# Hybrid two-layer trunk: gated delta-rule layer, then biased softmax attention

A Trainium2 kernel in Tile, and a series of changes to it. Each change is traced through the code, then its result is given.

The kernel streams weights in chunks of two 128-row tiles; each chunk is split into a float32r high part on ScalarE and a low part on VectorE, and TensorE forms three products per tile into PSUM. Projections run in plan order as blocks of eight chunks. Most other work (convolution, triangular inversion, delta-rule output, softmax) sits in Python generators on two lists, `bgq` and `bg2`, and `step` resumes one of them after each row tile, giving each list first turn alternately. `drain()` runs both lists until they are empty. The order in which this interleaving traces reads and writes of a shared tile fixes the dependencies; semaphores and slots are generated from it.

## The inputs

The reference program's inputs, by name, type and shape:

~~~text
x: float32 [1, 256, 2048]
norm_w: float32 [2, 2048]
a_w_in: float32 [1, 2048, 8224]
a_conv_w: float32 [1, 4, 6144]
a_a_log: float32 [1, 16]
a_dt_bias: float32 [1, 16]
a_out_norm_w: float32 [1, 128]
a_w_out: float32 [1, 2048, 2048]
b_w_in: float32 [1, 2048, 8192]
b_q_norm_w: float32 [1, 128]
b_k_norm_w: float32 [1, 128]
b_rel_bias: float32 [1, 16, 513]
b_w_out: float32 [1, 2048, 2048]
~~~

## The kernel

This version passes the check below.

~~~python
from contextlib import ExitStack
import concourse.bass as bass
import concourse.tile as tile
from concourse import mybir
from concourse._compat import with_exitstack
F32 = mybir.dt.float32
F32R = mybir.dt.float32r
BF16 = mybir.dt.bfloat16
AF = mybir.ActivationFunctionType
ALU = mybir.AluOpType
AX = mybir.AxisListType
P = 128
D = 2048
T = 256
H = 16
KT = D // P
EPS = 1e-6
NEG = -1e30
KC = 2
LOOK = 3
NWARM = 12
TIE0 = 4
TIE = 2
C_CONV = 0
C_NORM = 192
C_ONW = 224
C_QW = 225
C_KW = 226
C_DTB = 227
C_ALOG = 243
C_ALL = 259
@with_exitstack
def tile_hybrid_trunk(
    ctx: ExitStack,
    tc: tile.TileContext,
    xT: bass.AP,
    small: bass.AP,
    relb: bass.AP,
    a_w_in: bass.AP,
    a_w_out: bass.AP,
    b_w_in: bass.AP,
    b_w_out: bass.AP,
    outT: bass.AP,
):
    nc = tc.nc
    act, dve, pool, pe = nc.scalar, nc.vector, nc.gpsimd, nc.tensor
    const = ctx.enter_context(tc.tile_pool(name="const", bufs=1))
    big = ctx.enter_context(tc.tile_pool(name="big", bufs=1))
    wst = ctx.enter_context(tc.tile_pool(name="wst", bufs=3))
    work = ctx.enter_context(tc.tile_pool(name="work", bufs=2))
    tiny = ctx.enter_context(tc.tile_pool(name="tiny", bufs=2))
    psp = ctx.enter_context(tc.tile_pool(name="psp", bufs=2, space=bass.MemoryType.PSUM))
    pss = ctx.enter_context(tc.tile_pool(name="pss", bufs=4, space=bass.MemoryType.PSUM))
    def ps_small():
        return pss.tile([P, 512], F32, name="pss", tag="pss")
    def wk(tag, bufs=None):
        return work.tile([P, 4, T], F32, name=tag, tag=tag, bufs=bufs)
    def slot(tag, kb, dt=F32):
        return big.tile([P, kb * 256], dt, name=tag, tag=tag)
    sm = const.tile([P, C_ALL], F32, name="sm")
    x_sb = slot("gh", 16).rearrange("p (k t) -> p k t", k=KT)
    xv = xT.rearrange("(k p) t -> p k t", p=P)
    abm = slot("kT", 16)
    wab = abm[:, 0:512].rearrange("p (j c) -> p j c", j=KT)
    warm = abm[:, 2048:2304].bitcast(BF16)
    dve.memset(warm, 0.0)
    ps = ps_small()
    for _ in range(NWARM):
        pe.matmul(ps, lhsT=warm[:, :P], rhs=warm, start=True, stop=True)
    ident = const.tile([P, P], F32, name="ident")
    pool.memset(ident, 0.0)
    pool.affine_select(out=ident, in_=ident, compare_op=ALU.not_equal, fill=1.0, base=0,
                       pattern=[[-1, P]], channel_multiplier=1)
    lt_f = abm[:, 1024:1024 + P]
    pool.memset(lt_f, 1.0)
    pool.affine_select(out=lt_f, in_=lt_f, compare_op=ALU.is_ge, fill=0.0, base=0,
                       pattern=[[1, P]], channel_multiplier=-1)
    gt_f = abm[:, 1024 + P:1024 + 2 * P]
    pool.memset(gt_f, 1.0)
    pool.affine_select(out=gt_f, in_=gt_f, compare_op=ALU.is_gt, fill=0.0, base=0,
                       pattern=[[-1, P]], channel_multiplier=1)
    ones_f = const.tile([P, P], F32, name="ones_f")
    pool.memset(ones_f, 1.0)
    nhalf = const.tile([P, 16], F32, name="nhalf")
    pool.memset(nhalf, -0.5)
    gt_r = const.tile([P, P], F32R, name="gt_r")
    ones_r = const.tile([P, P], F32R, name="ones_r")
    def rsqrt(dst, src, scale, bias):
        n = src.shape[-1]
        t = tiny.tile([P, n], F32, name="rs_t", tag="rs_t")
        pool.tensor_scalar(out=t, in0=src, scalar1=scale, scalar2=bias, op0=ALU.mult, op1=ALU.add)
        pool.tensor_tensor(out=dst, in0=t, in1=nhalf[:, :n], op=ALU.pow)
    def conv_w(i, tap):
        c = C_CONV + 4 * i + tap
        return sm[:, c:c + 1]
    def norm_w(layer, kt):
        c = C_NORM + 16 * layer + kt
        return sm[:, c:c + 1]
    CPB = KT // KC
    plan = []
    for col in [512 * i for i in (0, 1, 2, 3, 4, 5, 6, 7, 12, 13, 14, 8, 9, 10, 11, 15)]:
        plan += [(a_w_in, col, c) for c in range(CPB)]
    CUT = (3 * CPB) // 4
    def cut_plan(w, col):
        p = []
        for c0, c1 in ((0, CUT), (CUT, CPB)):
            for j in range(2):
                p += [(w, col + 512 * j, c) for c in range(c0, c1)]
        for j in (2, 3):
            p += [(w, col + 512 * j, c) for c in range(CPB)]
        return p
    plan += cut_plan(a_w_out, 0)
    plan += cut_plan(b_w_in, 6144)
    for gi in range(4):
        plan += [(b_w_in, 4096 + 512 * gi, c) for c in range(CPB)]
    for gi in range(4):
        for col in (2048, 0):
            plan += [(b_w_in, col + 512 * gi, c) for c in range(CPB)]
    plan += cut_plan(b_w_out, 0)
    fetched, state = {}, {"next": 0, "use": 0}
    def fetch():
        i = state["next"]
        state["next"] += 1
        w, col, c = plan[i]
        if i < 8:
            ks = slice(2 * i, 2 * i + 2)
            if i >= TIE0:
                pool.tensor_copy(out=x_sb[0:1, 2 * i, 0:1], in_=state[i - TIE][0:1, 0, 0:1])
            nc.sync.dma_start(out=x_sb[:, ks], in_=xv[:, ks])
        elif i == 9:
            pool.tensor_copy(out=wab[0:1, 0, 0:1], in_=state[i - 1][0:1, 0, 0:1])
            nc.sync.dma_start(out=wab, in_=a_w_in.rearrange("(j p) c -> p j c", p=P)[:, :, 8192:8224])
        if i == 0:
            nc.sync.dma_start(out=sm, in_=small)
        wt = wst.tile([P, KC, 512], F32, name="wt", tag="wt", bufs=4)
        hi = wst.tile([P, KC, 512], F32R, name="whi", tag="whi")
        lo = wst.tile([P, KC, 512], F32R, name="wlo", tag="wlo")
        n = KC if i else 1
        for j in range(0, KC, n):
            js = slice(j, j + n)
            nc.sync.dma_start(out=wt[:, js], in_=w.rearrange("(j p) c -> p j c", p=P)[:, c * KC + j:c * KC + j + n,
                                                                                 col:col + 512])
            act.copy(out=hi[:, js], in_=wt[:, js])
            dve.tensor_tensor(out=lo[:, js], in0=wt[:, js], in1=hi[:, js].bitcast(F32), op=ALU.subtract)
        fetched[i], state[i] = (hi, lo), wt
    bgq, bg2 = [], []
    def advance(lane):
        while lane:
            if next(lane[0], None) is not None:
                return True
            lane.pop(0)
        return False
    turn = [0]
    def step(n=1):
        for _ in range(n):
            lanes = (bgq, bg2) if turn[0] else (bg2, bgq)
            turn[0] ^= 1
            for lane in lanes:
                if advance(lane):
                    break
    def drain():
        while bgq or bg2:
            step()
    def features(ps, s, j, kt, hi, lo, xh, xl):
        fs = slice(s * P, (s + 1) * P)
        pe.matmul(ps, lhsT=hi[:, j, fs], rhs=xh[:, kt, :], start=(kt == 0 and s % 2 == 0), stop=False,
                  skip_group_check=True)
        pe.matmul(ps, lhsT=hi[:, j, fs], rhs=xl[:, kt, :], start=False, stop=False, skip_group_check=True)
        pe.matmul(ps, lhsT=lo[:, j, fs], rhs=xh[:, kt, :], start=False, stop=(kt == KT - 1), skip_group_check=True)
    def tokens(ps, t, j, kt, hi, lo, xh, xl):
        ts_ = slice(t * P, (t + 1) * P)
        pe.matmul(ps, lhsT=xh[:, kt, ts_], rhs=hi[:, j, :], start=(kt == 0), stop=False)
        pe.matmul(ps, lhsT=xh[:, kt, ts_], rhs=lo[:, j, :], start=False, stop=False)
        pe.matmul(ps, lhsT=xl[:, kt, ts_], rhs=hi[:, j, :], start=False, stop=(kt == KT - 1))
    def chunk(kind, ps, xh, xl, rate=1, pre=None):
        i = state["use"]
        state["use"] += 1
        while state["next"] < min(i + 1 + LOOK, len(plan)):
            fetch()
        hi, lo = fetched.pop(i)
        ks = [plan[i][2] * KC + j for j in range(KC)]
        if i == len(plan) - 1:
            for b in range(2):
                for s in (2 * b, 2 * b + 1):
                    for j in range(KC):
                        features(ps[b][:, (s % 2) * T:(s % 2 + 1) * T], s, j, ks[j], hi, lo, xh, xl)
                out_part(b, ps[b])
            return
        for j, kt in enumerate(ks):
            if pre is not None:
                pre(kt)
            for s in range(4 if kind == "features" else 2):
                if isinstance(ps, list):
                    features(ps[s // 2][:, (s % 2) * T:(s % 2 + 1) * T], s, j, kt, hi, lo, xh, xl)
                else:
                    (features if kind == "features" else tokens)(ps[:, s, :], s, j, kt, hi, lo, xh, xl)
            step(rate)
    def acc(kind):
        shape = [P, 4, T] if kind == "features" else [P, 2, 512]
        return psp.tile(shape, F32, name="psp", tag="psp")
    def block(kind, xh, xl, rate=1, pre=None):
        ps = acc(kind)
        for _ in range(CPB):
            chunk(kind, ps, xh, xl, rate, pre)
        return ps
    def split(src, kt, layer, xh, xl):
        act.activation(out=xh[:, kt, :], in_=src, func=AF.Copy, scale=norm_w(layer, kt))
        dve.scalar_tensor_tensor(out=xl[:, kt, :], in0=src, scalar=norm_w(layer, kt),
                                 in1=xh[:, kt, :].bitcast(F32), op0=ALU.mult, op1=ALU.subtract)
    def split_tiles():
        return (slot("xh", 16, F32R).rearrange("p (k t) -> p k t", k=KT),
                slot("xl", 16, F32R).rearrange("p (k t) -> p k t", k=KT))
    def squares4(src, dst):
        sq = wk("raw", 1)
        for i in range(4):
            act.activation(out=sq[:, i, :], in_=src[:, i, :], func=AF.Square)
        for i in range(2):
            dve.tensor_tensor(out=sq[:, i, :], in0=sq[:, i, :], in1=sq[:, i + 2, :], op=ALU.add)
        dve.tensor_tensor(out=dst, in0=sq[:, 0, :], in1=sq[:, 1, :], op=ALU.add)
    def row_scales(part, name):
        col = work.tile([P, T], F32, name="gt", tag="gt")
        dve.reduce_sum(out=col, in_=part.rearrange("p k t -> p t k"), axis=AX.X)
        ps = ps_small()
        for t in range(2):
            pe.matmul(ps[:, t:t + 1], lhsT=col[:, t * P:(t + 1) * P], rhs=ones_f[:, 0:1], start=True, stop=True)
        ss = const.tile([P, 2], F32, name="ss_" + name)
        dve.tensor_copy(out=ss, in_=ps[:, :2])
        r = const.tile([P, 2], F32, name=name)
        rsqrt(r, ss, 1.0 / D, EPS)
        rB = const.tile([P, T], F32, name="rB", tag="rB")
        ps = ps_small()
        for t in range(2):
            dg = work.tile([P, P], F32, name="dg", tag="dg", bufs=1)
            dve.tensor_scalar(out=dg, in0=ident, scalar1=r[:, t:t + 1], scalar2=None, op0=ALU.mult)
            pe.matmul(ps[:, t * P:(t + 1) * P], lhsT=ones_f, rhs=dg, start=True, stop=True)
        dve.tensor_copy(out=rB, in_=ps[:, :T])
        return r, rB, ss
    xh, xl = split_tiles()
    scales = {}
    def x_stats():
        part = wk("cv")
        for j in range(4):
            squares4(x_sb[:, 4 * j:4 * j + 4, :], part[:, j, :])
            yield 1
        scales["x"] = row_scales(part, "rx")
        yield 1
    def ht(name, dt=F32):
        return const.tile([P, H, 2], dt, name=name)
    beta, g_r, gl_r = ht("beta"), ht("g_r", F32R), ht("gl_r", F32R)
    dl = slot("dl", 48).rearrange("p (h k c) -> p h k c", h=H, k=2)
    dec = dl[:, :, 1, :]
    def dl_work(k):
        return dl[:, 4 * k:4 * k + 4, 0, :].rearrange("p h (b d) -> p h b d", d=P)[:, :, 0::2, :]
    def decays():
        act.copy(out=gt_r, in_=gt_f)
        act.copy(out=ones_r, in_=ones_f)
        abr = slot("gl", 16, F32R)[:, :KT * 64 + 64]
        abv = abr[:, :KT * 64].rearrange("p (j a c) -> p j a c", a=2, c=32)
        act.copy(out=abr[:, KT * 64:], in_=ident[:, :64])
        act.copy(out=abv[:, :, 0, :], in_=wab)
        dve.tensor_tensor(out=abv[:, :, 1, :], in0=wab, in1=abv[:, :, 0, :].bitcast(F32), op=ALU.subtract)
        yield 1
        yield 1
        ps = ps_small()
        for kt in range(KT):
            fs = slice(kt * 64, kt * 64 + P)
            pe.matmul(ps[:, :T], lhsT=abr[:, fs], rhs=xh[:, kt, :], start=(kt == 0), stop=False)
            pe.matmul(ps[:, :T], lhsT=abr[:, fs], rhs=xl[:, kt, :], start=False, stop=(kt == KT - 1))
            if kt % 4 == 3:
                yield 1
        abT = abm[0:64, 1280:1280 + T]
        dve.tensor_copy(out=abT, in_=ps[0:64, :T])
        yield 1
        ps = ps_small()
        for t in range(2):
            pe.transpose(ps[:, t * 64:(t + 1) * 64], abT[:, t * P:(t + 1) * P], ident[:64, :64])
        ab = abm[:, 1536:1600].rearrange("p (c t) -> p c t", t=2)
        abp = abm[:, 1856:1984].rearrange("p (t a c) -> p c t a", t=2, a=2)
        dve.tensor_copy(out=abm[:, 1856:1984], in_=ps[:, :P])
        dve.tensor_tensor(out=ab, in0=abp[:, :, :, 0], in1=abp[:, :, :, 1], op=ALU.add)
        rx = scales["x"][0]
        for t in range(2):
            dve.tensor_scalar(out=ab[:, :, t], in0=ab[:, :, t], scalar1=rx[:, t:t + 1],
                              scalar2=None, op0=ALU.mult)
        y, ay, e, z, w2, q, eb = (abm[:, 1600 + 32 * i:1632 + 32 * i].rearrange("p (h t) -> p h t", t=2)
                                  for i in range(7))
        dve.tensor_tensor(out=y, in0=ab[:, 0:16, :],
                          in1=sm[:, C_DTB:C_DTB + H].unsqueeze(2).broadcast_to([P, H, 2]), op=ALU.add)
        dve.scalar_tensor_tensor(out=ay, in0=y, scalar=-1.0, in1=y, op0=ALU.mult, op1=ALU.max)
        nea = abm[:, 1840:1856]
        act.activation(out=nea, in_=sm[:, C_ALOG:C_ALOG + H], func=AF.Exp)
        act.activation(out=e, in_=ay, func=AF.Exp, scale=-1.0)
        act.activation(out=eb, in_=ab[:, 16:32, :], func=AF.Exp, scale=-1.0)
        yield 1
        dve.tensor_scalar(out=z, in0=e, scalar1=2.0, scalar2=None, op0=ALU.add)
        dve.reciprocal(out=z, in_=z)
        dve.tensor_tensor(out=z, in0=z, in1=e, op=ALU.mult)
        dve.tensor_tensor(out=w2, in0=z, in1=z, op=ALU.mult)
        dve.tensor_scalar(out=q, in0=w2, scalar1=1.0 / 17.0, scalar2=None, op0=ALU.mult)
        for n in (15, 13, 11, 9, 7, 5, 3):
            dve.scalar_tensor_tensor(out=q, in0=q, scalar=1.0 / n, in1=w2, op0=ALU.add, op1=ALU.mult)
        dve.scalar_tensor_tensor(out=q, in0=q, scalar=1.0, in1=z, op0=ALU.add, op1=ALU.mult)
        dve.tensor_scalar(out=y, in0=y, scalar1=0.0, scalar2=None, op0=ALU.max)
        dve.scalar_tensor_tensor(out=q, in0=q, scalar=2.0, in1=y, op0=ALU.mult, op1=ALU.add)
        dve.scalar_tensor_tensor(out=q, in0=q, scalar=-1.0, in1=nea.unsqueeze(2).broadcast_to([P, H, 2]),
                                 op0=ALU.mult, op1=ALU.mult)
        dve.tensor_copy(out=g_r, in_=q)
        dve.tensor_tensor(out=gl_r, in0=q, in1=g_r.bitcast(F32), op=ALU.subtract)
        yield 1
        dve.tensor_scalar(out=eb, in0=eb, scalar1=1.0, scalar2=None, op0=ALU.add)
        dve.reciprocal(out=beta, in_=eb)
        rbuf = slot("tt", 16, F32R).rearrange("p (b k c) -> p b k c", b=2, k=4)
        def rhs(gi):
            for half in range(2):
                for part, src in ((0, g_r), (1, gl_r)):
                    (pool if part else dve).tensor_tensor(
                        out=rbuf[:, gi % 2, 2 * half + part, :].rearrange("p (h c) -> p h c", h=4),
                        in0=lt_f.unsqueeze(1).broadcast_to([P, 4, P]),
                        in1=src[:, 4 * gi:4 * gi + 4, half].bitcast(F32).unsqueeze(2).broadcast_to([P, 4, P]),
                        op=ALU.mult)
        rhs(0)
        yield 1
        rhs(1)
        yield 1
        for gi in range(4):
            hs = slice(4 * gi, 4 * gi + 4)
            ps3 = [ps_small() for _ in range(3)]
            for dst, lhs, half in ((ps3[0], gt_r, 0), (ps3[1], ones_r, 1), (ps3[2], gt_r, 1)):
                for part in range(2):
                    pe.matmul(dst, lhsT=lhs, rhs=rbuf[:, gi % 2, 2 * half + part, :],
                              start=(part == 0), stop=(part == 1))
            v0 = ps3[0].rearrange("p (h c) -> p h c", h=4)
            tail = tiny.tile([P, 4], F32, name="tail", tag="tail")
            dve.tensor_copy(out=tail, in_=v0[:, :, P - 1])
            act.activation(out=dec[:, hs, 0:128], in_=v0, func=AF.Exp)
            act.activation(out=dec[:, hs, 256:384], in_=ps3[2].rearrange("p (h c) -> p h c", h=4), func=AF.Exp)
            for i in range(4):
                act.activation(out=dec[:, 4 * gi + i, 128:256], in_=ps3[1][:, i * P:(i + 1) * P], func=AF.Exp,
                               bias=tail[:, i:i + 1])
            yield 1
            if gi < 2:
                rhs(gi + 2)
            yield 1
            for c in (0, 256):
                dve.tensor_tensor(out=dec[:, hs, c:c + 128], in0=dec[:, hs, c:c + 128],
                                  in1=lt_f.unsqueeze(1).broadcast_to([P, 4, P]), op=ALU.mult)
            yield 1
    def conv(ps, i0):
        raw = wk("raw", 1)
        dve.tensor_tensor(out=raw, in0=ps, in1=scales["x"][1].unsqueeze(1).broadcast_to([P, 4, T]), op=ALU.mult)
        cv = wk("cv")
        yield cv
        for i in range(4):
            act.activation(out=cv[:, i, :], in_=raw[:, i, :], func=AF.Copy, scale=conv_w(i0 + i, 3))
            for s in (1, 2, 3):
                dve.scalar_tensor_tensor(out=cv[:, i, s:], in0=raw[:, i, :T - s], scalar=conv_w(i0 + i, 3 - s),
                                         in1=cv[:, i, s:], op0=ALU.mult, op1=ALU.add)
            if i % 2:
                yield cv
    ssq = ht("ssq")
    qmem = {}
    def q_conv(gi, ps):
        for cv in conv(ps, 4 * gi):
            yield 1
        qmem[gi] = cv
    def q_rest(gi):
        if gi == 0:
            qmem["q"] = slot("gh", 16).rearrange("p (h t) -> p h t", h=H)
        q = qmem["q"][:, 4 * gi:4 * gi + 4, :]
        act.activation(out=q, in_=qmem[gi], func=AF.Silu)
        yield 1
        sq = wk("raw", 1).rearrange("p h t -> p (h t)")
        for p in range(2):
            ps = ps_small()
            for i in range(2):
                for t in range(2):
                    pe.transpose(ps[:, i * T + t * P:i * T + (t + 1) * P],
                                 q[:, 2 * p + i, t * P:(t + 1) * P], ident)
            act.activation(out=sq[:, p * 512:(p + 1) * 512], in_=ps, func=AF.Square)
            yield 1
        dve.reduce_sum(out=ssq[:, 4 * gi:4 * gi + 4, :], in_=sq.rearrange("p (h t d) -> p h t d", h=4, t=2),
                       axis=AX.X)
        yield 1
    ssk, rk, nbr, epq = ht("ssk"), ht("rk"), ht("nbr"), ht("epq")
    lmem = {}
    def k_small(gi, ps):
        for cv in conv(ps, 16 + 4 * gi):
            yield 1
        kq = slot("kT" if gi % 2 else "gl", 16, F32R).rearrange("p (a h c) -> p a h c", a=2, h=4)
        q = qmem["q"][:, 4 * gi:4 * gi + 4, :]
        act.activation(out=cv, in_=cv, func=AF.Silu)
        act.copy(out=kq[:, 0, :, T:2 * T], in_=q)
        dve.tensor_tensor(out=kq[:, 1, :, T:2 * T], in0=q, in1=kq[:, 0, :, T:2 * T].bitcast(F32), op=ALU.subtract)
        yield 1
        act.copy(out=kq[:, 0, :, 0:T], in_=cv)
        dve.tensor_tensor(out=kq[:, 1, :, 0:T], in0=cv, in1=kq[:, 0, :, 0:T].bitcast(F32), op=ALU.subtract)
        yield 1
        yield 1
        def products(i):
            h = 4 * gi + i
            ps0, ps1 = ps_small(), ps_small()
            for dst, c in ((ps0, 0), (ps1[:, :T], P)):
                for n, (a, b) in enumerate(((0, 0), (0, 1), (1, 0))):
                    rhs = kq[:, b, i, :]
                    if c:
                        rhs = rhs.rearrange("p (k t) -> p k t", k=2)[:, :, P:2 * P]
                    pe.matmul(dst, lhsT=kq[:, a, i, c:c + P], rhs=rhs, start=(n == 0), stop=(n == 2))
            for src, c in ((ps0, slice(0, T)), (ps1[:, :T], slice(T, T + P))):
                n = c.stop - c.start
                dve.tensor_tensor(out=dl[:, h, :, c], in0=src.rearrange("p (k c) -> p k c", k=2),
                                  in1=dec[:, h, c].unsqueeze(1).broadcast_to([P, 2, n]), op=ALU.mult)
        def squares(i):
            h = 4 * gi + i
            for t in range(2):
                junk = work.tile([P, P], F32, name="dg", tag="dg", bufs=1)
                dve.tensor_tensor_reduce(out=junk, in0=dl[:, h, 0, t * T:t * T + P], in1=ident, scale=1.0, scalar=0.0,
                                         op0=ALU.mult, op1=ALU.add, accum_out=ssk[:, h, t:t + 1])
        for i in range(5):
            if i < 4:
                products(i)
            if i > 0:
                squares(i - 1)
            yield 1
        hs = slice(4 * gi, 4 * gi + 4)
        kk = ssk[:, hs, :]
        pool.tensor_scalar(out=kk, in0=kk, scalar1=EPS, scalar2=None, op0=ALU.add)
        pool.tensor_tensor(out=rk[:, hs, :], in0=kk, in1=nhalf[:, :8].rearrange("p (h t) -> p h t", t=2), op=ALU.pow)
        dve.reciprocal(out=kk, in_=kk)
        pool.tensor_tensor(out=rk[:, hs, :], in0=rk[:, hs, :], in1=beta[:, hs, :], op=ALU.mult)
        dve.scalar_tensor_tensor(out=nbr[:, hs, :], in0=kk, scalar=-1.0, in1=beta[:, hs, :], op0=ALU.mult, op1=ALU.mult)
    tmem = {}
    def inversion():
        m1 = slot("gh", 16).rearrange("p (k a b) -> p k a b", k=4, a=32)
        m2 = slot("gl", 16)
        tt = slot("tt", 16).rearrange("p (a c) -> p a c", c=P)
        tmem["tt"] = tt
        stg, lb, xb, tmp = (m1[:, i] for i in range(4))
        xr = m2[:, 0:1024].rearrange("p (a b) -> p a b", b=32)
        xt = m2[:, 1024:2048].rearrange("p (a b) -> p a b", b=32)
        t64 = m2[:, 2048:4096].rearrange("p (a b) -> p a b", b=64)
        for b in range(4):
            pr = slice(32 * b, 32 * b + 32)
            for t in range(2):
                act.copy(
                    out=stg[pr].rearrange("p (h t) c -> p h t c", t=2)[:, :, t, :],
                    in_=dl[pr, :, 0, T * t + 32 * b:T * t + 32 * b + 32])
            yield 1
        xbf = xb.rearrange("p a b -> p (a b)")
        pool.memset(xbf, 0.0)
        pool.memset(xbf[:, 0:1024:33], 1.0)
        pool.memset(tt, 0.0)
        pool.memset(t64[0:32, :, 32:64], 0.0)
        yield 1
        dve.transpose(out=lb, in_=stg.rearrange("p a c -> p c a"))
        nbrT = const.tile([P, 32], F32, name="nbrT")
        nbr_f = nbr.rearrange("p h t -> p (h t)")
        dve.transpose(out=nbrT, in_=nbr_f)
        yield 1
        dve.tensor_tensor(out=lb, in0=lb, in1=nbrT.unsqueeze(2).broadcast_to([P, 32, 32]), op=ALU.mult)
        yield 1
        for s in range(31):
            n, m = 31 - s, s + 1
            l_s = lb[:, s + 1:, s].unsqueeze(2).broadcast_to([P, n, m])
            x_s = xb[:, s, 0:m].unsqueeze(1).broadcast_to([P, n, m])
            dve.tensor_tensor(out=tmp[:, :n, :m], in0=l_s, in1=x_s, op=ALU.mult)
            dve.tensor_tensor(out=xb[:, s + 1:, 0:m], in0=xb[:, s + 1:, 0:m], in1=tmp[:, :n, :m], op=ALU.add)
            yield 1
        dve.transpose(out=xt.rearrange("p a c -> p c a"), in_=xb)
        yield 1
        dve.transpose(out=xr.rearrange("p a j -> p j a"), in_=xb.rearrange("p c j -> p j c"))
        yield 1
        v1 = m1[:, 0]
        def diag(hh, r0, c0, n):
            c0 += T * (hh % 2)
            return dl[r0:r0 + n, hh // 2, 0, c0:c0 + n]
        for q0 in range(0, 32, 16):
            ps = ps_small()
            for i in range(16):
                for b in (0, 2):
                    r, c = 32 * b, 32 * b + 32
                    pe.matmul(ps[c:c + 32, i * 32:(i + 1) * 32], lhsT=diag(q0 + i, r, c, 32),
                              rhs=xr[r:r + 32, q0 + i, :], start=True, stop=True, tile_position=(r, c))
            for c in (32, 96):
                dve.tensor_tensor(out=v1[c:c + 32, q0:q0 + 16, :],
                                  in0=ps[c:c + 32].rearrange("p (a b) -> p a b", b=32),
                                  in1=nbr_f[c:c + 32, q0:q0 + 16].unsqueeze(2).broadcast_to([32, 16, 32]),
                                  op=ALU.mult)
            yield 1
            for b in (2 * (q0 // 16), 2 * (q0 // 16) + 1):
                pr = slice(32 * b, 32 * b + 32)
                (pool.tensor_copy if b % 2 else act.copy)(out=tt[pr, :, 32 * b:32 * b + 32], in_=xt[pr])
                if b < 2:
                    act.copy(out=t64[pr, :, 32 * b:32 * b + 32], in_=xr[pr])
                yield 1
        for q0 in range(0, 32, 16):
            ps, ps2 = ps_small(), ps_small()
            for i in range(16):
                hh = q0 + i
                for b in (0, 2):
                    r, c = 32 * b, 32 * b + 32
                    pe.matmul(ps[r:r + 32, i * 32:(i + 1) * 32], lhsT=v1[c:c + 32, hh, :],
                              rhs=xt[c:c + 32, hh, :], start=True, stop=True, tile_position=(c, r))
                pe.matmul(ps2[32:64, i * 32:(i + 1) * 32], lhsT=xt[32:64, hh, :], rhs=v1[32:64, hh, :],
                          start=True, stop=True, tile_position=(32, 32))
            for r in (0, 64):
                act.copy(out=tt[r:r + 32, q0:q0 + 16, r + 32:r + 64],
                         in_=ps[r:r + 32].rearrange("p (a b) -> p a b", b=32))
            act.copy(out=t64[32:64, q0:q0 + 16, 0:32], in_=ps2[32:64].rearrange("p (a b) -> p a b", b=32))
            yield 1
            yield 1
        v2 = m1[64:128].rearrange("p k a b -> p (k a b)")[:, 0:2048].rearrange("p (a b) -> p a b", b=64)
        for q0 in range(0, 32, 8):
            ps = ps_small()
            for i in range(8):
                pe.matmul(ps[64:128, i * 64:(i + 1) * 64], lhsT=diag(q0 + i, 0, 64, 64), rhs=t64[0:64, q0 + i, :],
                          start=True, stop=True, tile_position=(0, 64))
            dve.tensor_tensor(out=v2[:, q0:q0 + 8, :], in0=ps[64:128].rearrange("p (a b) -> p a b", b=64),
                              in1=nbr_f[64:128, q0:q0 + 8].unsqueeze(2).broadcast_to([64, 8, 64]), op=ALU.mult)
            yield 1
        for q0 in range(0, 32, 8):
            ps = ps_small()
            for i in range(8):
                pe.matmul(ps[0:64, i * 64:(i + 1) * 64], lhsT=v2[:, q0 + i, :], rhs=tt[64:128, q0 + i, 64:128],
                          start=True, stop=True, tile_position=(64, 0))
            act.copy(out=tt[0:64, q0:q0 + 8, 64:128], in_=ps[0:64].rearrange("p (a b) -> p a b", b=64))
            yield 1
        pool.tensor_scalar(out=epq, in0=ssq, scalar1=EPS, scalar2=EPS * P, op0=ALU.add, op1=ALU.mult)
    zmem = {}
    def za_small(gi, ps):
        if gi == 0:
            zmem["z"] = slot("kT", 16).rearrange("p (t d) -> p t d", t=2)
        for t in range(2):
            act.activation(out=zmem["z"][:, t, 512 * gi:512 * (gi + 1)], in_=ps[:, t, :], func=AF.Silu,
                           scale=scales["x"][0][:, t:t + 1])
        yield 1
        if gi == 3:
            yield 1
            on = dl_work(2)
            for t in range(2):
                dve.tensor_tensor(out=on[:, :, t, :], in0=on[:, :, t, :],
                                  in1=zmem["z"][:, t, 1536:].rearrange("p (h d) -> p h d", d=P), op=ALU.mult)
            yield 1
            yield from gated(3)
    gmem = {}
    def v_small(gi, ps):
        for cv in conv(ps, 32 + 4 * gi):
            yield 1
        if gi == 0:
            gmem["h"] = slot("gh", 16, F32R).rearrange("p (h t) -> p h t", h=H)
            gmem["l"] = slot("gl", 16, F32R).rearrange("p (h t) -> p h t", h=H)
        vb, vs, on, sq = (dl_work(k) for k in range(4))
        tt, l01, z = tmem["tt"], dl[:, :, 0, P:2 * P], zmem["z"]
        h0 = 4 * gi
        act.activation(out=cv, in_=cv, func=AF.Silu)
        yield 1
        yield 1
        for p in range(2):
            ps = ps_small()
            for i in range(2):
                for t in range(2):
                    pe.transpose(ps[:, i * T + t * P:i * T + (t + 1) * P],
                                 cv[:, 2 * p + i, t * P:(t + 1) * P], ident)
            dve.tensor_tensor(out=vb[:, 2 * p:2 * p + 2], in0=ps.rearrange("p (h t d) -> p h t d", h=2, t=2),
                              in1=rk[:, h0 + 2 * p:h0 + 2 * p + 2, :].unsqueeze(3).broadcast_to([P, 2, 2, P]),
                              op=ALU.mult)
        yield 1
        for t in range(2):
            ps = ps_small()
            for i in range(4):
                pe.matmul(ps[:, i * P:(i + 1) * P], lhsT=tt[:, 2 * (h0 + i) + t, :], rhs=vb[:, i, t, :],
                          start=True, stop=True)
            act.copy(out=vs[:, :, t, :], in_=ps.rearrange("p (h d) -> p h d", d=P))
            yield 1
            if t == 0:
                ps = ps_small()
                for i in range(4):
                    pe.matmul(ps[:, i * P:(i + 1) * P], lhsT=l01[:, h0 + i, :], rhs=vs[:, i, 0, :],
                              start=True, stop=True)
                for i in range(4):
                    dve.scalar_tensor_tensor(out=vb[:, i, 1, :], in0=ps[:, i * P:(i + 1) * P],
                                             scalar=nbr[:, h0 + i, 1:2], in1=vb[:, i, 1, :],
                                             op0=ALU.mult, op1=ALU.add)
                yield 1
        bg2.append(v_back(gi))
    def v_back(gi):
        vb, vs, on, sq = (dl_work(k) for k in range(4))
        z, h0 = zmem["z"], 4 * gi
        po = [ps_small(), ps_small()]
        for p in range(2):
            for i in (2 * p, 2 * p + 1):
                a, o = dec[:, h0 + i, :], po[p][:, (i % 2) * T:(i % 2 + 1) * T]
                pe.matmul(o[:, 0:P], lhsT=a[:, 0:P], rhs=vs[:, i, 0, :], start=True, stop=True)
                pe.matmul(o[:, P:T], lhsT=a[:, P:T], rhs=vs[:, i, 0, :], start=True, stop=False)
                pe.matmul(o[:, P:T], lhsT=a[:, T:T + P], rhs=vs[:, i, 1, :], start=False, stop=True)
            act.activation(out=sq[:, 2 * p:2 * p + 2], in_=po[p].rearrange("p (h t d) -> p h t d", h=2, t=2),
                           func=AF.Square)
        yield 1
        so = tiny.tile([P, 4, 2], F32, name="so", tag="so")
        ro = tiny.tile([P, 4, 2], F32, name="ro", tag="ro")
        dve.reduce_sum(out=so, in_=sq, axis=AX.X)
        dve.scalar_tensor_tensor(out=so, in0=so, scalar=1.0 / P, in1=epq[:, h0:h0 + 4, :],
                                 op0=ALU.mult, op1=ALU.add)
        pool.tensor_tensor(out=ro, in0=so, in1=nhalf[:, :8].rearrange("p (h t) -> p h t", t=2), op=ALU.pow)
        yield 1
        yield 1
        if gi == 3:
            for p in range(2):
                dve.tensor_tensor(out=on[:, 2 * p:2 * p + 2], in0=po[p].rearrange("p (h t d) -> p h t d", h=2, t=2),
                                  in1=ro[:, 2 * p:2 * p + 2, :].unsqueeze(3).broadcast_to([P, 2, 2, P]), op=ALU.mult)
            yield 1
            return
        for i in range(4):
            for t in range(2):
                c = (i % 2) * T + t * P
                dve.scalar_tensor_tensor(out=on[:, i, t, :], in0=po[i // 2][:, c:c + P], scalar=ro[:, i, t:t + 1],
                                         in1=z[:, t, (h0 + i) * P:(h0 + i + 1) * P], op0=ALU.mult, op1=ALU.mult)
        yield 1
        yield 1
        yield from gated(gi)
    def gated(gi):
        on, h0 = dl_work(2), 4 * gi
        for p in range(2):
            ps = ps_small()
            for i in range(2):
                for t in range(2):
                    pe.transpose(ps[:, i * T + t * P:i * T + (t + 1) * P], on[:, 2 * p + i, t, :], ident)
            hs = slice(h0 + 2 * p, h0 + 2 * p + 2)
            gh, gl = (gmem[k][:, hs, :].rearrange("p h t -> p (h t)") for k in "hl")
            act.activation(out=gh, in_=ps, func=AF.Copy, scale=sm[:, C_ONW:C_ONW + 1])
            dve.scalar_tensor_tensor(out=gl, in0=ps, scalar=sm[:, C_ONW:C_ONW + 1], in1=gh.bitcast(F32),
                                     op0=ALU.mult, op1=ALU.subtract)
        yield 1
    def x_split(kt):
        split(x_sb[:, kt, :], kt, 0, xh, xl)
    for gi in range(4):
        ps = block("features", xh, xl, pre=x_split if gi == 0 else None)
        if gi == 0:
            bgq.append(x_stats())
        bgq.append(q_conv(gi, ps))
        if gi == 0:
            bgq.append(decays())
        else:
            if gi == 1:
                bgq.append(q_rest(0))
            bgq.append(q_rest(gi))
    for gi in range(4):
        ps = block("features", xh, xl)
        bgq.append(k_small(gi, ps))
    for gi in range(3):
        ps = block("tokens", xh, xl)
        if gi == 0:
            drain()
        bgq.append(za_small(gi, ps))
        if gi == 0:
            bgq.append(inversion())
    for gi in range(4):
        ps = block("features", xh, xl)
        if gi == 0:
            drain()
        bgq.append(v_small(gi, ps))
    bgq.append(za_small(3, block("tokens", xh, xl)))
    hmem = {}
    def ha_small(j, ps):
        if j == 0:
            m = slot("dl", 48)
            hmem["m"] = m
            hmem["h"] = m[:, :2 * D].rearrange("p (k t) -> p k t", k=KT)
            hmem["x"] = split_tiles()
            hmem["s"] = m[:, 8192:9216].rearrange("p (j t) -> p j t", j=4)
        (xh, xl), h = hmem["x"], hmem["h"][:, 4 * j:4 * j + 4, :]
        nc.gpsimd.dma_start(out=h, in_=xv[:, 4 * j:4 * j + 4, :])
        yield 1
        if j < 2:
            dve.tensor_copy(out=hmem["h"][0:1, 4 * j + 8, 0:1], in_=ps[0:1, 0, 0:1])
        yield 1
        dve.tensor_tensor(out=h, in0=ps, in1=h, op=ALU.add)
        yield 1
        for i in range(4):
            split(h[:, i, :], 4 * j + i, 1, xh, xl)
            yield 1
        squares4(h, hmem["s"][:, j, :])
        yield 1
    bmem = {}
    def b_setup():
        scales["h"] = row_scales(hmem["s"], "rh")
        ssh2 = scales["h"][2]
        uh = const.tile([P, 2], F32, name="uh")
        pool.tensor_scalar(out=uh, in0=ssh2, scalar1=1.0 / D, scalar2=EPS, op0=ALU.mult, op1=ALU.add)
        pool.tensor_scalar(out=uh, in0=uh, scalar1=EPS, scalar2=None, op0=ALU.mult)
        wqk = const.tile([P, 1], F32, name="wqk")
        pool.tensor_scalar(out=wqk, in0=sm[:, C_QW:C_QW + 1], scalar1=sm[:, C_KW:C_KW + 1],
                           scalar2=float(P) ** -0.5, op0=ALU.mult, op1=ALU.mult)
        bias = hmem["m"][:, 2 * D:4 * D].rearrange("p (h k) -> p h k", h=H)
        bmem.update(uh=uh, wqk=wqk, bias=bias,
                    z=slot("tt", 16).rearrange("p (h t) -> p h t", h=H))
        yield 1
    def a_done(j, ps):
        bgq.append(ha_small(j, ps))
    pa = [acc("features") for _ in range(2)]
    first = True
    for n in (CUT, CPB - CUT):
        for j in range(2):
            if n != CUT and j == 0:
                drain()
            for _ in range(n):
                if first:
                    first = False
                    while "h" not in gmem:
                        step()
                chunk("features", pa[j], gmem["h"], gmem["l"], 2)
            if n != CUT:
                a_done(j, pa[j])
    for j in (2, 3):
        a_done(j, block("features", gmem["h"], gmem["l"]))
    bgq.append(b_setup())
    def zb_small(gi, ps):
        z = bmem["z"][:, 4 * gi:4 * gi + 4, :]
        dve.tensor_tensor(out=z, in0=ps, in1=scales["h"][1].unsqueeze(1).broadcast_to([P, 4, T]), op=ALU.mult)
        bias, hs = bmem["bias"], slice(4 * gi, 4 * gi + 4)
        dve.tensor_copy(out=bias[0:1, 4 * gi, 0:1], in_=z[0:1, 0, 0:1])
        nc.gpsimd.dma_start(out=bias[:, hs, :], in_=relb[:, hs, :])
        pool.memset(bias[0:64, hs, 192:256], NEG)
        yield 1
        act.activation(out=z, in_=z, func=AF.Silu)
        yield 1
    while "x" not in hmem:
        step()
    xh, xl = hmem["x"]
    pb = [acc("features") for _ in range(2)]
    for n in (CUT, CPB - CUT):
        for j in range(2):
            if n != CUT and j == 0:
                drain()
            for _ in range(n):
                chunk("features", pb[j], xh, xl)
            if n != CUT:
                bgq.append(zb_small(j, pb[j]))
    for j in (2, 3):
        bgq.append(zb_small(j, block("features", xh, xl)))
    def vb_small(gi, ps):
        if gi == 0:
            bmem["v"] = slot("kT", 16).rearrange("p (t d) -> p t d", t=2)
        for t in range(2):
            act.activation(out=bmem["v"][:, t, 512 * gi:512 * (gi + 1)], in_=ps[:, t, :], func=AF.Copy,
                           scale=scales["h"][0][:, t:t + 1])
        yield 1
    for gi in range(4):
        bgq.append(vb_small(gi, block("tokens", xh, xl)))
    def qk_norm(ps, scale, dst):
        ssn = tiny.tile([P, 2, 4], F32, name="ssn", tag="so")
        rn = tiny.tile([P, 2, 4], F32, name="rn", tag="ro")
        sq = wk("cv").rearrange("p h t -> p (h t)")
        act.activation(out=sq, in_=ps.rearrange("p t d -> p (t d)"), func=AF.Square)
        yield 1
        yield 1
        dve.reduce_sum(out=ssn, in_=sq.rearrange("p (t h d) -> p t h d", t=2, d=P), axis=AX.X)
        for t in range(2):
            pool.tensor_scalar(out=ssn[:, t, :], in0=ssn[:, t, :], scalar1=1.0 / P, scalar2=bmem["uh"][:, t:t + 1],
                               op0=ALU.mult, op1=ALU.add)
        pool.tensor_tensor(out=rn, in0=ssn, in1=nhalf[:, :8].rearrange("p (t h) -> p t h", t=2), op=ALU.pow)
        yield 1
        yield 1
        n = wk("cv").rearrange("p h t -> p (h t)").rearrange("p (t d) -> p t d", t=2)
        for t in range(2):
            dve.tensor_tensor(out=n[:, t, :].rearrange("p (h d) -> p h d", d=P),
                              in0=ps[:, t, :].rearrange("p (h d) -> p h d", d=P),
                              in1=rn[:, t, :].unsqueeze(2).broadcast_to([P, 4, P]), op=ALU.mult)
        yield 1
        yield 1
        for p in range(2):
            pt = ps_small()
            for i in range(2):
                c = (2 * p + i) * P
                for t in range(2):
                    pe.transpose(pt[:, i * T + t * P:i * T + (t + 1) * P], n[:, t, c:c + P], ident)
            d = dst[:, 2 * p:2 * p + 2, :].rearrange("p h t -> p (h t)")
            if scale is None:
                act.copy(out=d, in_=pt)
            else:
                act.activation(out=d, in_=pt, func=AF.Copy, scale=scale)
            yield 1
    def attend(gi, qn, kn):
        if gi == 0:
            gmem["h"] = slot("gh", 16, F32R).rearrange("p (h t) -> p h t", h=H)
            gmem["l"] = slot("gl", 16, F32R).rearrange("p (h t) -> p h t", h=H)
        st = {}
        def scores(i):
            h = 4 * gi + i
            bias = bmem["bias"]
            ps = ps_small()
            pe.matmul(ps[:, 0:128], lhsT=qn[:, i, 0:128], rhs=kn[:, i, 0:128], start=True, stop=True)
            pe.matmul(ps[:, 128:384], lhsT=qn[:, i, 128:256], rhs=kn[:, i, :], start=True, stop=True)
            if i == 0:
                st["s"] = wk("raw", 1).rearrange("p h t -> p (h t)")
            s = st["s"][:, 384 * (i % 2):384 * (i % 2 + 1)]
            mx = tiny.tile([P, 2], F32, name="mx", tag="mx")
            sums = tiny.tile([P, 2], F32, name="sums", tag="sums")
            parts = ((0, 128, bias[:, h, 128:256]), (128, 384, bias[:, h, :]))
            for t, (a, b, bi) in enumerate(parts):
                dve.tensor_tensor_reduce(out=s[:, a:b], in0=ps[:, a:b], in1=bi, scale=1.0, scalar=-3e38,
                                         op0=ALU.add, op1=ALU.max, accum_out=mx[:, t:t + 1])
            dve.tensor_scalar(out=mx, in0=mx, scalar1=-1.0, scalar2=None, op0=ALU.mult)
            for t, (a, b, _) in enumerate(parts):
                act.activation(out=s[:, a:b], in_=s[:, a:b], func=AF.Exp, bias=mx[:, t:t + 1],
                               accum_out=sums[:, t:t + 1])
            st[i] = (s, sums)
        def weights(i):
            s, sums = st[i]
            dve.reciprocal(out=sums, in_=sums)
            for t, (a, b) in enumerate(((0, 128), (128, 384))):
                dve.tensor_scalar(out=s[:, a:b], in0=s[:, a:b], scalar1=sums[:, t:t + 1], scalar2=None, op0=ALU.mult)
        def turned(i):
            s, _ = st[i]
            ps = ps_small()
            for a in (0, 128, 256):
                pe.transpose(ps[:, a:a + P], s[:, a:a + P], ident)
            pT = work.tile([P, 384], F32, name="pT", tag="pT")
            act.copy(out=pT, in_=ps[:, :384])
            st[i] = pT
        def values(i):
            h = 4 * gi + i
            pT, v = st.pop(i), bmem["v"]
            vs = slice(h * P, (h + 1) * P)
            ps = ps_small()
            pe.matmul(ps[:, 0:256], lhsT=v[:, 0, vs], rhs=pT[:, 0:256], start=True, stop=False)
            pe.matmul(ps[:, 128:256], lhsT=v[:, 1, vs], rhs=pT[:, 256:384], start=False, stop=True)
            gt = work.tile([P, T], F32, name="gt", tag="gt")
            dve.tensor_tensor(out=gt, in0=ps[:, :T], in1=bmem["z"][:, h, :], op=ALU.mult)
            act.copy(out=gmem["h"][:, h, :], in_=gt)
            dve.tensor_tensor(out=gmem["l"][:, h, :], in0=gt, in1=gmem["h"][:, h, :].bitcast(F32), op=ALU.subtract)
        stages = (scores, weights, turned, values)
        for n in range(4 + len(stages) - 1):
            for k in reversed(range(len(stages))):
                if 0 <= n - k < 4:
                    stages[k](n - k)
            yield 1
    for gi in range(4):
        c = 1024 * (gi % 2)
        psk = block("tokens", xh, xl)
        if gi == 0:
            drain()
        kn, qn = (hmem["m"][:, b + c:b + c + 1024].rearrange("p (h t) -> p h t", h=4) for b in (8192, 10240))
        bgq.append(qk_norm(psk, bmem["wqk"][:, 0:1], kn))
        psq = block("tokens", xh, xl)
        bgq.append(qk_norm(psq, None, qn))
        bgq.append(attend(gi, qn, kn))
    ov = outT.rearrange("(k p) t -> p k t", p=P)
    h_r = hmem["h"]
    def out_part(b, ps):
        o4 = wk("cv")
        for i in range(2):
            k = 12 + 2 * b + i
            dve.tensor_tensor(out=o4[:, i, :], in0=ps[:, i * T:(i + 1) * T], in1=h_r[:, k, :], op=ALU.add)
            nc.sync.dma_start(out=ov[:, k, :], in_=o4[:, i, :])
    def out_small(j, ps):
        ks = slice(4 * j, 4 * j + 4)
        o4 = wk("cv")
        dve.tensor_tensor(out=o4, in0=ps, in1=h_r[:, ks], op=ALU.add)
        nc.sync.dma_start(out=ov[:, ks], in_=o4)
        yield 1
    po = [acc("features") for _ in range(2)]
    for n in (CUT, CPB - CUT):
        for j in range(2):
            if n != CUT and j == 0:
                drain()
            for _ in range(n):
                chunk("features", po[j], gmem["h"], gmem["l"])
            if n != CUT:
                bgq.append(out_small(j, po[j]))
    bgq.append(out_small(2, block("features", gmem["h"], gmem["l"])))
    ps = [ps_small(), ps_small()]
    for _ in range(CPB):
        chunk("features", ps, gmem["h"], gmem["l"])
def kernel(x, norm_w, a_w_in, a_conv_w, a_a_log, a_dt_bias, a_out_norm_w, a_w_out,
           b_w_in, b_q_norm_w, b_k_norm_w, b_rel_bias, b_w_out):
    import numpy as np
    import concourse.bacc as _bacc
    import concourse.tile as _tile
    from concourse import mybir as _mybir
    from concourse.bass_utils import run_bass_kernel_spmd as _run
    a = {k: np.asarray(v) for k, v in dict(
        x=x, norm_w=norm_w, a_w_in=a_w_in, a_conv_w=a_conv_w, a_a_log=a_a_log, a_dt_bias=a_dt_bias,
        a_out_norm_w=a_out_norm_w, a_w_out=a_w_out, b_w_in=b_w_in, b_q_norm_w=b_q_norm_w,
        b_k_norm_w=b_k_norm_w, b_rel_bias=b_rel_bias, b_w_out=b_w_out).items()}
    small = np.concatenate([
        a["a_conv_w"][0].reshape(4, 48, P).transpose(2, 1, 0).reshape(P, 192),
        a["norm_w"].reshape(2, KT, P).transpose(2, 0, 1).reshape(P, 32),
        a["a_out_norm_w"].reshape(P, 1), a["b_q_norm_w"].reshape(P, 1), a["b_k_norm_w"].reshape(P, 1),
        np.broadcast_to(a["a_dt_bias"].reshape(1, H), (P, H)),
        np.broadcast_to(a["a_a_log"].reshape(1, H), (P, H)),
    ], axis=1)
    rev = a["b_rel_bias"][0][:, ::-1]
    win = np.lib.stride_tricks.sliding_window_view(rev, T, axis=1)[:, 1:P + 1][:, ::-1]
    feeds = {
        "xT": a["x"][0].T, "small": small, "relb": win.transpose(1, 0, 2),
        "a_w_in": a["a_w_in"][0], "a_w_out": a["a_w_out"][0],
        "b_w_in": a["b_w_in"][0], "b_w_out": a["b_w_out"][0],
    }
    nc = _bacc.Bacc("TRN2", target_bir_lowering=False, num_devices=1)
    arrays, args = {}, []
    for name, v in feeds.items():
        v = np.ascontiguousarray(v)
        arrays[f"in_{name}_dram"] = v
        args.append(nc.dram_tensor(f"in_{name}_dram", v.shape, _mybir.dt.from_np(v.dtype), kind="ExternalInput").ap())
    args.append(nc.dram_tensor("out_0_dram", (D, T), F32, kind="ExternalOutput").ap())
    with _tile.TileContext(nc, schedule_with_timeline_sim=True) as tc:
        tile_hybrid_trunk(tc, *args)
    r = _run(nc, [arrays], core_ids=[0])
    return np.ascontiguousarray(r.results[0]["out_0_dram"].T).reshape(1, T, D)
~~~

## The check

Each version is built for the chip and then run in the instruction-level simulator with its race detector on. The run must end, and the outputs must be finite and agree with the reference within bounds. A version can fail by a data race (a PSUM bank conflict among them), a semaphore race, a deadlock, NaN or inf, wrong values, a read of memory that it has not written, or a refusal by the build. The simulator fills memory that was never written with NaN and refuses most reads of bytes that still belong to an earlier tile. Tile gives a tile its slot at its first write; tiles of one tag take their slots in the order in which the code first writes them, while other ready work may be reordered; a deadlock over slots is found when the kernel is built.

## Change 1, to the kernel above

~~~diff
--- before.py
+++ after.py
@@ -161,9 +161,9 @@
     def drain():
         while bgq or bg2:
             step()
-    def features(ps, s, j, kt, hi, lo, xh, xl):
+    def features(ps, s, j, kt, hi, lo, xh, xl, alone=False):
         fs = slice(s * P, (s + 1) * P)
-        pe.matmul(ps, lhsT=hi[:, j, fs], rhs=xh[:, kt, :], start=(kt == 0 and s % 2 == 0), stop=False,
+        pe.matmul(ps, lhsT=hi[:, j, fs], rhs=xh[:, kt, :], start=(kt == 0 and (alone or s % 2 == 0)), stop=False,
                   skip_group_check=True)
         pe.matmul(ps, lhsT=hi[:, j, fs], rhs=xl[:, kt, :], start=False, stop=False, skip_group_check=True)
         pe.matmul(ps, lhsT=lo[:, j, fs], rhs=xh[:, kt, :], start=False, stop=(kt == KT - 1), skip_group_check=True)
@@ -180,18 +180,17 @@
         hi, lo = fetched.pop(i)
         ks = [plan[i][2] * KC + j for j in range(KC)]
         if i == len(plan) - 1:
-            for b in range(2):
-                for s in (2 * b, 2 * b + 1):
-                    for j in range(KC):
-                        features(ps[b][:, (s % 2) * T:(s % 2 + 1) * T], s, j, ks[j], hi, lo, xh, xl)
-                out_part(b, ps[b])
+            for s in range(4):
+                for j in range(KC):
+                    features(ps[s][:, :T], s, j, ks[j], hi, lo, xh, xl, True)
+                out_part(s, ps[s])
             return
         for j, kt in enumerate(ks):
             if pre is not None:
                 pre(kt)
             for s in range(4 if kind == "features" else 2):
                 if isinstance(ps, list):
-                    features(ps[s // 2][:, (s % 2) * T:(s % 2 + 1) * T], s, j, kt, hi, lo, xh, xl)
+                    features(ps[s][:, :T], s, j, kt, hi, lo, xh, xl, True)
                 else:
                     (features if kind == "features" else tokens)(ps[:, s, :], s, j, kt, hi, lo, xh, xl)
             step(rate)
@@ -355,8 +354,7 @@
             for s in (1, 2, 3):
                 dve.scalar_tensor_tensor(out=cv[:, i, s:], in0=raw[:, i, :T - s], scalar=conv_w(i0 + i, 3 - s),
                                          in1=cv[:, i, s:], op0=ALU.mult, op1=ALU.add)
-            if i % 2:
-                yield cv
+            yield cv
     ssq = ht("ssq")
     qmem = {}
     def q_conv(gi, ps):
@@ -541,7 +539,12 @@
                                   in1=zmem["z"][:, t, 1536:].rearrange("p (h d) -> p h d", d=P), op=ALU.mult)
             yield 1
             yield from gated(3)
-    gmem = {}
+    gmem = {"done": 0}
+    def ready(mem):
+        def pre(kt):
+            while mem["done"] <= kt:
+                step()
+        return pre
     def v_small(gi, ps):
         for cv in conv(ps, 32 + 4 * gi):
             yield 1
@@ -629,6 +632,7 @@
             act.activation(out=gh, in_=ps, func=AF.Copy, scale=sm[:, C_ONW:C_ONW + 1])
             dve.scalar_tensor_tensor(out=gl, in0=ps, scalar=sm[:, C_ONW:C_ONW + 1], in1=gh.bitcast(F32),
                                      op0=ALU.mult, op1=ALU.subtract)
+        gmem["done"] = h0 + 4
         yield 1
     def x_split(kt):
         split(x_sb[:, kt, :], kt, 0, xh, xl)
@@ -667,6 +671,7 @@
             hmem["h"] = m[:, :2 * D].rearrange("p (k t) -> p k t", k=KT)
             hmem["x"] = split_tiles()
             hmem["s"] = m[:, 8192:9216].rearrange("p (j t) -> p j t", j=4)
+            hmem["done"] = 0
         (xh, xl), h = hmem["x"], hmem["h"][:, 4 * j:4 * j + 4, :]
         nc.gpsimd.dma_start(out=h, in_=xv[:, 4 * j:4 * j + 4, :])
         yield 1
@@ -677,6 +682,7 @@
         yield 1
         for i in range(4):
             split(h[:, i, :], 4 * j + i, 1, xh, xl)
+            hmem["done"] = 4 * j + i + 1
             yield 1
         squares4(h, hmem["s"][:, j, :])
         yield 1
@@ -697,17 +703,12 @@
     def a_done(j, ps):
         bgq.append(ha_small(j, ps))
     pa = [acc("features") for _ in range(2)]
-    first = True
     for n in (CUT, CPB - CUT):
         for j in range(2):
             if n != CUT and j == 0:
                 drain()
             for _ in range(n):
-                if first:
-                    first = False
-                    while "h" not in gmem:
-                        step()
-                chunk("features", pa[j], gmem["h"], gmem["l"], 2)
+                chunk("features", pa[j], gmem["h"], gmem["l"], 2, ready(gmem))
             if n != CUT:
                 a_done(j, pa[j])
     for j in (2, 3):
@@ -732,7 +733,7 @@
             if n != CUT and j == 0:
                 drain()
             for _ in range(n):
-                chunk("features", pb[j], xh, xl)
+                chunk("features", pb[j], xh, xl, 1, ready(hmem))
             if n != CUT:
                 bgq.append(zb_small(j, pb[j]))
     for j in (2, 3):
@@ -783,6 +784,7 @@
         if gi == 0:
             gmem["h"] = slot("gh", 16, F32R).rearrange("p (h t) -> p h t", h=H)
             gmem["l"] = slot("gl", 16, F32R).rearrange("p (h t) -> p h t", h=H)
+            gmem["done"] = 0
         st = {}
         def scores(i):
             h = 4 * gi + i
@@ -828,6 +830,7 @@
             dve.tensor_tensor(out=gt, in0=ps[:, :T], in1=bmem["z"][:, h, :], op=ALU.mult)
             act.copy(out=gmem["h"][:, h, :], in_=gt)
             dve.tensor_tensor(out=gmem["l"][:, h, :], in0=gt, in1=gmem["h"][:, h, :].bitcast(F32), op=ALU.subtract)
+            gmem["done"] = h + 1
         stages = (scores, weights, turned, values)
         for n in range(4 + len(stages) - 1):
             for k in reversed(range(len(stages))):
@@ -846,12 +849,10 @@
         bgq.append(attend(gi, qn, kn))
     ov = outT.rearrange("(k p) t -> p k t", p=P)
     h_r = hmem["h"]
-    def out_part(b, ps):
-        o4 = wk("cv")
-        for i in range(2):
-            k = 12 + 2 * b + i
-            dve.tensor_tensor(out=o4[:, i, :], in0=ps[:, i * T:(i + 1) * T], in1=h_r[:, k, :], op=ALU.add)
-            nc.sync.dma_start(out=ov[:, k, :], in_=o4[:, i, :])
+    def out_part(s, ps):
+        o = last_out[:, s, :]
+        dve.tensor_tensor(out=o, in0=ps[:, :T], in1=h_r[:, 12 + s, :], op=ALU.add)
+        nc.sync.dma_start(out=ov[:, 12 + s, :], in_=o)
     def out_small(j, ps):
         ks = slice(4 * j, 4 * j + 4)
         o4 = wk("cv")
@@ -864,11 +865,12 @@
             if n != CUT and j == 0:
                 drain()
             for _ in range(n):
-                chunk("features", po[j], gmem["h"], gmem["l"])
+                chunk("features", po[j], gmem["h"], gmem["l"], 1, ready(gmem))
             if n != CUT:
                 bgq.append(out_small(j, po[j]))
     bgq.append(out_small(2, block("features", gmem["h"], gmem["l"])))
-    ps = [ps_small(), ps_small()]
+    ps = [ps_small() for _ in range(4)]
+    last_out = wk("cv")
     for _ in range(CPB):
         chunk("features", ps, gmem["h"], gmem["l"])
 def kernel(x, norm_w, a_w_in, a_conv_w, a_a_log, a_dt_bias, a_out_norm_w, a_w_out,
~~~

This change gives the last output block four `ps_small` tiles, makes `conv` yield after every group, and gates three split projections with `ready` on `done` counters. Two things are to be checked: whether `v_back(3)` writes `on` before `za_small(3)` multiplies it in place, and whether each of the four `pss` tiles gets a slot and accumulates its own feature group from a cleared start.

A `block` gives 16 steps. `conv` now yields five times, so `v_small` yields 11 times and its 12th resumption runs `bg2.append(v_back(gi))`; `v_back(0)` to `v_back(2)` yield six times each. The three blocks after the drain offer 48 steps for 51 yields, and two or three steps only end a `v_small`. So `v_back(2)` carries five or six resumptions into the tokens block of `za_small(3)`, leaving `v_small(3)` 11 or 10 of its 12.

`za_small(3)` is queued behind it. Inside `advance`, the resumption that appends `v_back(3)` goes straight on into `za_small(3)`. With the lists alternating, the third resumption of `za_small(3)` multiplies `on` after one of `v_back(3)`, which writes `on` in its fourth. The product and `gated(3)` take group 2's values.

Each last-block tile is one 2 KiB bank of `bufs=4`, free by the `drain()` in the `po` loop. `alone` starts each group at `kt == 0` in its own bank. That place holds; heads 12 to 15 are wrong.

Verdict: it gives wrong values.

Result: the version gave wrong values.

~~~text
output 0 (1, 256, 2048): relative error 1.151e+00 (under 2e-2 is asked for); farthest at (0, 79, 813): 62.936866760253906 for -32.48604202270508
~~~

## Change 2, to the kernel above

~~~diff
--- before.py
+++ after.py
@@ -161,9 +161,9 @@
     def drain():
         while bgq or bg2:
             step()
-    def features(ps, s, j, kt, hi, lo, xh, xl):
+    def features(ps, s, j, kt, hi, lo, xh, xl, alone=False):
         fs = slice(s * P, (s + 1) * P)
-        pe.matmul(ps, lhsT=hi[:, j, fs], rhs=xh[:, kt, :], start=(kt == 0 and s % 2 == 0), stop=False,
+        pe.matmul(ps, lhsT=hi[:, j, fs], rhs=xh[:, kt, :], start=(kt == 0 and (alone or s % 2 == 0)), stop=False,
                   skip_group_check=True)
         pe.matmul(ps, lhsT=hi[:, j, fs], rhs=xl[:, kt, :], start=False, stop=False, skip_group_check=True)
         pe.matmul(ps, lhsT=lo[:, j, fs], rhs=xh[:, kt, :], start=False, stop=(kt == KT - 1), skip_group_check=True)
@@ -180,18 +180,17 @@
         hi, lo = fetched.pop(i)
         ks = [plan[i][2] * KC + j for j in range(KC)]
         if i == len(plan) - 1:
-            for b in range(2):
-                for s in (2 * b, 2 * b + 1):
-                    for j in range(KC):
-                        features(ps[b][:, (s % 2) * T:(s % 2 + 1) * T], s, j, ks[j], hi, lo, xh, xl)
-                out_part(b, ps[b])
+            for s in range(4):
+                for j in range(KC):
+                    features(ps[s][:, :T], s, j, ks[j], hi, lo, xh, xl, True)
+                out_part(s, ps[s])
             return
         for j, kt in enumerate(ks):
             if pre is not None:
                 pre(kt)
             for s in range(4 if kind == "features" else 2):
                 if isinstance(ps, list):
-                    features(ps[s // 2][:, (s % 2) * T:(s % 2 + 1) * T], s, j, kt, hi, lo, xh, xl)
+                    features(ps[s][:, :T], s, j, kt, hi, lo, xh, xl, True)
                 else:
                     (features if kind == "features" else tokens)(ps[:, s, :], s, j, kt, hi, lo, xh, xl)
             step(rate)
@@ -355,8 +354,7 @@
             for s in (1, 2, 3):
                 dve.scalar_tensor_tensor(out=cv[:, i, s:], in0=raw[:, i, :T - s], scalar=conv_w(i0 + i, 3 - s),
                                          in1=cv[:, i, s:], op0=ALU.mult, op1=ALU.add)
-            if i % 2:
-                yield cv
+            yield cv
     ssq = ht("ssq")
     qmem = {}
     def q_conv(gi, ps):
@@ -534,14 +532,20 @@
                            scale=scales["x"][0][:, t:t + 1])
         yield 1
         if gi == 3:
-            yield 1
+            while not gmem["on"]:
+                yield 1
             on = dl_work(2)
             for t in range(2):
                 dve.tensor_tensor(out=on[:, :, t, :], in0=on[:, :, t, :],
                                   in1=zmem["z"][:, t, 1536:].rearrange("p (h d) -> p h d", d=P), op=ALU.mult)
             yield 1
             yield from gated(3)
-    gmem = {}
+    gmem = {"done": 0, "on": False}
+    def ready(mem):
+        def pre(kt):
+            while mem["done"] <= kt:
+                step()
+        return pre
     def v_small(gi, ps):
         for cv in conv(ps, 32 + 4 * gi):
             yield 1
@@ -607,6 +611,7 @@
             for p in range(2):
                 dve.tensor_tensor(out=on[:, 2 * p:2 * p + 2], in0=po[p].rearrange("p (h t d) -> p h t d", h=2, t=2),
                                   in1=ro[:, 2 * p:2 * p + 2, :].unsqueeze(3).broadcast_to([P, 2, 2, P]), op=ALU.mult)
+            gmem["on"] = True
             yield 1
             return
         for i in range(4):
@@ -629,6 +634,7 @@
             act.activation(out=gh, in_=ps, func=AF.Copy, scale=sm[:, C_ONW:C_ONW + 1])
             dve.scalar_tensor_tensor(out=gl, in0=ps, scalar=sm[:, C_ONW:C_ONW + 1], in1=gh.bitcast(F32),
                                      op0=ALU.mult, op1=ALU.subtract)
+        gmem["done"] = h0 + 4
         yield 1
     def x_split(kt):
         split(x_sb[:, kt, :], kt, 0, xh, xl)
@@ -667,6 +673,7 @@
             hmem["h"] = m[:, :2 * D].rearrange("p (k t) -> p k t", k=KT)
             hmem["x"] = split_tiles()
             hmem["s"] = m[:, 8192:9216].rearrange("p (j t) -> p j t", j=4)
+            hmem["done"] = 0
         (xh, xl), h = hmem["x"], hmem["h"][:, 4 * j:4 * j + 4, :]
         nc.gpsimd.dma_start(out=h, in_=xv[:, 4 * j:4 * j + 4, :])
         yield 1
@@ -677,6 +684,7 @@
         yield 1
         for i in range(4):
             split(h[:, i, :], 4 * j + i, 1, xh, xl)
+            hmem["done"] = 4 * j + i + 1
             yield 1
         squares4(h, hmem["s"][:, j, :])
         yield 1
@@ -697,17 +705,12 @@
     def a_done(j, ps):
         bgq.append(ha_small(j, ps))
     pa = [acc("features") for _ in range(2)]
-    first = True
     for n in (CUT, CPB - CUT):
         for j in range(2):
             if n != CUT and j == 0:
                 drain()
             for _ in range(n):
-                if first:
-                    first = False
-                    while "h" not in gmem:
-                        step()
-                chunk("features", pa[j], gmem["h"], gmem["l"], 2)
+                chunk("features", pa[j], gmem["h"], gmem["l"], 2, ready(gmem))
             if n != CUT:
                 a_done(j, pa[j])
     for j in (2, 3):
@@ -828,6 +831,7 @@
             dve.tensor_tensor(out=gt, in0=ps[:, :T], in1=bmem["z"][:, h, :], op=ALU.mult)
             act.copy(out=gmem["h"][:, h, :], in_=gt)
             dve.tensor_tensor(out=gmem["l"][:, h, :], in0=gt, in1=gmem["h"][:, h, :].bitcast(F32), op=ALU.subtract)
+            gmem["done"] = h + 1
         stages = (scores, weights, turned, values)
         for n in range(4 + len(stages) - 1):
             for k in reversed(range(len(stages))):
@@ -846,12 +850,10 @@
         bgq.append(attend(gi, qn, kn))
     ov = outT.rearrange("(k p) t -> p k t", p=P)
     h_r = hmem["h"]
-    def out_part(b, ps):
-        o4 = wk("cv")
-        for i in range(2):
-            k = 12 + 2 * b + i
-            dve.tensor_tensor(out=o4[:, i, :], in0=ps[:, i * T:(i + 1) * T], in1=h_r[:, k, :], op=ALU.add)
-            nc.sync.dma_start(out=ov[:, k, :], in_=o4[:, i, :])
+    def out_part(s, ps):
+        o = last_out[:, s, :]
+        dve.tensor_tensor(out=o, in0=ps[:, :T], in1=h_r[:, 12 + s, :], op=ALU.add)
+        nc.sync.dma_start(out=ov[:, 12 + s, :], in_=o)
     def out_small(j, ps):
         ks = slice(4 * j, 4 * j + 4)
         o4 = wk("cv")
@@ -864,11 +866,12 @@
             if n != CUT and j == 0:
                 drain()
             for _ in range(n):
-                chunk("features", po[j], gmem["h"], gmem["l"])
+                chunk("features", po[j], gmem["h"], gmem["l"], 1, ready(gmem))
             if n != CUT:
                 bgq.append(out_small(j, po[j]))
     bgq.append(out_small(2, block("features", gmem["h"], gmem["l"])))
-    ps = [ps_small(), ps_small()]
+    ps = [ps_small() for _ in range(4)]
+    last_out = wk("cv")
     for _ in range(CPB):
         chunk("features", ps, gmem["h"], gmem["l"])
 def kernel(x, norm_w, a_w_in, a_conv_w, a_a_log, a_dt_bias, a_out_norm_w, a_w_out,
~~~

This change gives the last block four `ps_small` tiles, yields more often in `conv`, makes `za_small` wait on `gmem["on"]`, and gates the `pa` and `po` chunks with `ready(gmem)`. Two things are to be checked: whether `v_back(3)` keeps advancing while `za_small(3)` loops on the flag, and whether `gmem["done"]`, carried over from `gated`, counts only slices `attend` has written when `po` reads them.

While the flag is false, `za_small(3)` yields 1 and keeps the head of `bgq`. `v_small(3)` stood ahead of it there, so `v_back(3)` is already in `bg2`. `step` flips `turn[0]` on every call and polls `bg2` first on every second one, so `v_back(3)` moves whatever `bgq` does. Its fourth resumption writes `on` and then sets `gmem["on"] = True`. The multiply is traced after that write, and the `drain()` before rows 12 to 15 of `pa` terminates.

`gated(3)` leaves `gmem["done"]` at 16. `qk_norm` yields eight times and `attend` seven, with `values(3)` in the seventh. The 16-step key block that follows the queuing of `attend(gi)` covers 8 + 7 = 15. So `attend(0)`, `attend(1)` and `attend(2)` end in the key blocks of groups 1, 2 and 3, and `gmem["done"] = h + 1` has run from 1 to 12.

The first `po` pass reads `kt` 0 to 11, all written. Its 24 steps cover the 15 yields of the last `qk_norm` and `attend(3)`, and the `drain()` after it leaves 16 before `kt` 12 to 15.

Verdict: it passes the check.

Result: the version passed the check.

## Change 3, on top of change 2

~~~diff
--- before.py
+++ after.py
@@ -735,7 +735,7 @@
             if n != CUT and j == 0:
                 drain()
             for _ in range(n):
-                chunk("features", pb[j], xh, xl)
+                chunk("features", pb[j], xh, xl, 1, ready(hmem))
             if n != CUT:
                 bgq.append(zb_small(j, pb[j]))
     for j in (2, 3):
@@ -786,6 +786,7 @@
         if gi == 0:
             gmem["h"] = slot("gh", 16, F32R).rearrange("p (h t) -> p h t", h=H)
             gmem["l"] = slot("gl", 16, F32R).rearrange("p (h t) -> p h t", h=H)
+            gmem["done"] = 0
         st = {}
         def scores(i):
             h = 4 * gi + i
@@ -831,7 +832,6 @@
             dve.tensor_tensor(out=gt, in0=ps[:, :T], in1=bmem["z"][:, h, :], op=ALU.mult)
             act.copy(out=gmem["h"][:, h, :], in_=gt)
             dve.tensor_tensor(out=gmem["l"][:, h, :], in0=gt, in1=gmem["h"][:, h, :].bitcast(F32), op=ALU.subtract)
-            gmem["done"] = h + 1
         stages = (scores, weights, turned, values)
         for n in range(4 + len(stages) - 1):
             for k in reversed(range(len(stages))):
@@ -866,7 +866,7 @@
             if n != CUT and j == 0:
                 drain()
             for _ in range(n):
-                chunk("features", po[j], gmem["h"], gmem["l"], 1, ready(gmem))
+                chunk("features", po[j], gmem["h"], gmem["l"])
             if n != CUT:
                 bgq.append(out_small(j, po[j]))
     bgq.append(out_small(2, block("features", gmem["h"], gmem["l"])))
~~~

This change gates the `pb` chunks with `ready(hmem)`, ungates the `po` chunks, zeroes `gmem["done"]` in `attend`, and drops its update in `values`. Two things are to be checked: whether `values` has written each slice of `gmem["h"]` and `gmem["l"]` before a `po` chunk reads it, and whether no `ready(gmem)` wait is still to run once `gmem["done"]` is zeroed.

`attend` yields seven times and `values(3)` is traced before the last of them; `qk_norm` yields eight times. Both wait in `bgq` when the next group's key block starts, and its 16 steps cover 8 + 7 = 15. So `attend(0)`, `attend(1)` and `attend(2)` have traced their writes of heads 0 to 11 before the query block of group 3 begins. The ungated first `po` pass reads `kt` 0 to 11. The 24 steps of that pass complete `attend(3)`, the `drain()` ahead of `kt` 12 to 15 would run any rest, and the remaining output blocks come later still, so every read follows its write.

`ready(gmem)` is passed to the `pa` chunks, and `pre(kt)` spins inside `chunk` itself, so each wait has returned when its chunk does. `gated(2)` has set 12 before them and `gated(3)`, within the steps of the first `pa` pass, sets 16. `attend` is first queued after the whole `pa` and `pb` loops, so its `gmem["done"] = 0` strands no wait.

The `pb` chunks spin on `hmem`, a separate dictionary: `ha_small(2)` has left 12 there, and `ha_small(3)`, within the steps of the first `pb` pass, makes it 16 before `kt` 12.

Verdict: it passes the check.

Result: the version passed the check.
